# A change to a kernel

A Trainium2 kernel in Tile for eight cores. Each change is traced through the code before it is run; then its result is given, and at the end why.

## The inputs

From the reference program:

~~~python
D_MODEL = 1024
BATCH = 1
SEQ = 512
DEPTH = 2
GRID_W = 64
Q_BLOCK = 128
ROPE_THETA = 10000.0
EPS = 1e-6
N_HEADS_A = 8
N_KV_A = 2
GROUP_A = N_HEADS_A // N_KV_A
HEAD_DIM_A = 64
WIDTH_A = N_HEADS_A * HEAD_DIM_A
N_HEADS_B = 8
Q_LORA = 384
KV_LORA = 256
QK_NOPE = 64
QK_ROPE = 32
V_DIM_B = 64
WIDTH_B = N_HEADS_B * V_DIM_B
IN_SIZES = (WIDTH_A, N_KV_A * HEAD_DIM_A, N_KV_A * HEAD_DIM_A, Q_LORA, KV_LORA, QK_ROPE, D_MODEL, D_MODEL)
IN_COLS = sum(IN_SIZES)
N_MOD = 6
N_EXPERTS = 16
N_GROUPS = 4
EXPERTS_PER_GROUP = N_EXPERTS // N_GROUPS
TOP_K = 2
D_EXPERT = 512
MOE_BLOCK = 128
kernel_name = "hybrid_gqa_mla_grouped_moe_encoder"
_drawn_inputs = setup_float32
def setup_float32(seed: int = 0) -> dict:
    key = jax.random.key(0)
    ks = jax.random.split(key, 22)
    f32 = jnp.float32
    nrm = lambda k, shape, s: jax.random.normal(k, shape, f32) * s
    gain = lambda k, shape: 1.0 + 0.01 * jax.random.normal(k, shape, f32)
    return {
        "x": nrm(ks[0], (BATCH, SEQ, D_MODEL), 1.0),
        "c": nrm(ks[1], (BATCH, D_MODEL), 1.0),
        "w_ada": nrm(ks[2], (DEPTH, D_MODEL, N_MOD * D_MODEL), 0.5 * D_MODEL ** -0.5),
        "b_ada": nrm(ks[3], (DEPTH, N_MOD * D_MODEL), 0.01),
        "norm1": gain(ks[4], (DEPTH, D_MODEL)),
        "w_in": nrm(ks[5], (DEPTH, D_MODEL, IN_COLS), D_MODEL ** -0.5),
        "q_norm_a": gain(ks[6], (DEPTH, HEAD_DIM_A)),
        "k_norm_a": gain(ks[7], (DEPTH, HEAD_DIM_A)),
        "q_a_norm": gain(ks[8], (DEPTH, Q_LORA)),
        "kv_norm": gain(ks[9], (DEPTH, KV_LORA)),
        "w_q_b": nrm(ks[10], (DEPTH, Q_LORA, N_HEADS_B * (QK_NOPE + QK_ROPE)), Q_LORA ** -0.5),
        "w_kv_b": nrm(ks[11], (DEPTH, KV_LORA, N_HEADS_B * (QK_NOPE + V_DIM_B)), KV_LORA ** -0.5),
        "w_proj_a": nrm(ks[12], (DEPTH, WIDTH_A, D_MODEL), WIDTH_A ** -0.5),
        "w_proj_b": nrm(ks[13], (DEPTH, WIDTH_B, D_MODEL), WIDTH_B ** -0.5),
        "w_o": nrm(ks[14], (DEPTH, D_MODEL, D_MODEL), D_MODEL ** -0.5),
        "norm2": gain(ks[15], (DEPTH, D_MODEL)),
        "w_router": nrm(ks[16], (D_MODEL, N_EXPERTS), D_MODEL ** -0.5),
        "router_bias": nrm(ks[17], (N_EXPERTS,), 0.01),
        "w1": nrm(ks[18], (DEPTH, N_EXPERTS, D_MODEL, D_EXPERT), D_MODEL ** -0.5),
        "w3": nrm(ks[19], (DEPTH, N_EXPERTS, D_MODEL, D_EXPERT), D_MODEL ** -0.5),
        "w2": nrm(ks[20], (DEPTH, N_EXPERTS, D_EXPERT, D_MODEL), D_EXPERT ** -0.5),
        "norm_f": gain(ks[21], (D_MODEL,)),
    }
def setup_float32(seed=0):
    import zlib
    import numpy as np
    out = dict(_drawn_inputs(seed))
    spreads = {}
    factors = {'norm1': 5.885,
     'q_norm_a': 8.0,
     'k_norm_a': 8.0,
     'q_a_norm': 8.0,
     'kv_norm': 8.0,
     'norm_f': 5.486}
    for name, (base, spread) in spreads.items():
        noise = np.random.default_rng([zlib.crc32(name.encode()), seed]).standard_normal(out[name].shape)
        drawn = base * np.exp(spread * noise) if base else spread * noise
        out[name] = __import__('jax').numpy.asarray(drawn.astype(out[name].dtype))
    for name, factor in factors.items():
        out[name] = (out[name] * factor).astype(out[name].dtype)
    return out
def setup_inputs():
    return {k: jnp.asarray(v).astype(jnp.bfloat16) for k, v in setup_float32(0).items()}
~~~

## The kernel

This version passes the check below. Parts that the changes do not touch are left out, as marked.

~~~python
import numpy as np
import concourse.bass as bass
from concourse import mybir
BF, F16, F32, F32R = mybir.dt.bfloat16, mybir.dt.float16, mybir.dt.float32, mybir.dt.float32r
ALU, ACT, AX = mybir.AluOpType, mybir.ActivationFunctionType, mybir.AxisListType
G8 = [list(range(8))]
C8 = ("core_a", "core_b", "hbm")
EPS = 1e-6
def input_shard_spec():
    return {
        "x": (None, C8, None), "c": (None, C8), "w_ada": (None, C8, None),
        "w1": (None, C8, None, None), "w3": (None, C8, None, None), "w2": (None, C8, None, None),
    }
def rope_tables():
    row = np.repeat(np.arange(8, dtype=np.float32), 64)
    col = np.tile(np.arange(64, dtype=np.float32), 8)
    def cs(rot):
# ... lines 18 to 20 left out
        return np.cos(ang).T.astype(np.float32), np.sin(ang).T.astype(np.float32)
    ca, sa = cs(64)
    cb, sb = cs(32)
    ta = np.concatenate([ca, ca, -sa, sa], 0)
    tbr = np.concatenate([cb, cb, -sb, sb], 0)
    tb = np.concatenate([np.ones((64, 512), np.float32), tbr], 0) * np.float32(96.0 ** -0.5)
    tk = np.ascontiguousarray(tbr.reshape(64, 8, 64).transpose(1, 0, 2))
    return ta, tb.astype(np.float32), tk
def kernel(tc, ins, outs):
    nc = tc.nc
    out = outs[0]
    V, S, P, T, Y = nc.vector, nc.scalar, nc.gpsimd, nc.tensor, nc.sync
    ta_np, tb_np, tk_np = rope_tables()
    sel_np = np.zeros((8, 16, 2, 128), np.float32)
    for r in range(8):
        for j in range(2):
            sel_np[r, 2 * r + j, j, :] = 1.0
    d_ta = nc.inline_tensor(ta_np, name="ropea")
    d_tb = nc.inline_tensor(tb_np, name="ropeb")
    d_tk = nc.inline_tensor(tk_np, name="ropek")
    d_sel = nc.inline_tensor(sel_np, name="expsel")
    d_id = nc.inline_tensor(np.eye(128, dtype=np.float32), name="ident")
    pid = Y.partition_id()
    with tc.sbuf_pool(name="const", bufs=1) as cst, tc.sbuf_pool(name="wt", bufs=1) as wt, \
            tc.sbuf_pool(name="act", bufs=1) as act, tc.sbuf_pool(name="tmp", bufs=2) as tmp, \
# ... lines 46 to 132 stand in the diff
        V.tensor_copy(idh[:], id32[:])
        ones32 = cst.tile([128, 128], F32, name="ones32")
        V.memset(ones32[:], 1.0)
        ones = cst.tile([128, 128], F32R, name="ones")
        V.tensor_copy(ones[:], ones32[:])
        epsc = cst.tile([128, 1], F32, name="epsc")
# ... lines 139 to 147 stand in the diff
        rb32 = cst.tile([64, 16], F32, name="rb32")
        P.tensor_copy(rb32[:], rb[:])
        xT = act.tile([128, 8, 64], F32, name="xT")
        pt = bank((128, 8, 64), BF)
        for k in range(8):
            T.transpose(pt[:, k, :], xr[:, k * 128:(k + 1) * 128], idb[0:64, 0:64])
        V.tensor_copy(xT[:], pt[:])
        vec1 = cst.tile([128, 96], F32, name="vec1")
        pt = bank((128, 96), BF)
        T.transpose(pt[:], vr1[:], idb[0:96, 0:96])
        V.tensor_copy(vec1[:], pt[:])
        vec2 = cst.tile([128, 54], F32, name="vec2")
        pt = bank((128, 54), BF)
        T.transpose(pt[:], vr2[:], idb[0:54, 0:54])
        V.tensor_copy(vec2[:], pt[:])
        c32 = cst.tile([128, 1], F32, name="c32")
        V.tensor_copy(c32[:], crow[:])
        cth = cst.tile([128, 1], F32, name="cth")
        S.activation(cth[:], c32[:], ACT.Tanh, scale=0.5)
        cs = cst.tile([128, 1], F32, name="cs")
        V.scalar_tensor_tensor(cs[:], cth[:], 1.0, c32[:], ALU.add, ALU.mult)
        V.tensor_scalar(cs[:], cs[:], 0.5, None, ALU.mult)
        c2 = cst.tile([128, 2], F16, name="c2")
# ... lines 171 to 177 stand in the diff
                T.matmul(pm[:, j, :], wada[:, g // 48, (g % 48) * 128:(g % 48 + 1) * 128], c2[:], start=True, stop=True)
# ... lines 179 to 185 stand in the diff
        def mv(l, m):
            return mod[:, l * 48 + m * 8:l * 48 + m * 8 + 8]
        def norm_scale(nvec, sc, name):
            a = cst.tile([128, 8], F32, name=name)
            V.scalar_tensor_tensor(a[:], sc, 1.0, nvec, ALU.add, ALU.mult)
            return a
        def rstd_of(dst, src, inv_n):
            S.activation(dst, src, ACT.Ln, scale=inv_n, bias=epsc[:][0:dst.shape[0]])
            S.activation(dst, dst, ACT.Exp, scale=-0.5)
        def newton(r, v, inv_n, tag):
            t = tmp.tile([128, r.free_size()], F32, name="nw" + tag, tag=tag, bufs=5 if tag == "f2k" else 1)[0:r.shape[0]]
            if len(r.shape) == 3:
                t = t.rearrange("p (a b) -> p a b", a=r.shape[1])
            V.tensor_tensor(t, r, r, ALU.mult)
            V.tensor_tensor(t, t, v, ALU.mult)
# ... lines 201 to 206 stand in the diff
            for k in range(8):
                T.matmul(pb[:], ones[:], sq[:, k, :], start=(k == 0), stop=(k == 7))
            rs = tmp.tile([128, 64], F32, name="rs")
            rstd_of(rs[:], pb[:], 1.0 / 1024)
            h = tmp.tile([128, 8, 64], F32, name="hn")
            V.tensor_tensor(h[:], xT[:], rs[:][:, None, :].to_broadcast([128, 8, 64]), ALU.mult)
            for k in range(8):
                if B is None:
                    V.tensor_scalar(h[:, k, :], h[:, k, :], A[:, k:k + 1], None, ALU.mult)
# ... lines 216 to 223 stand in the diff
            h = layer_norm(A1, mv(l, 0))
            hl = act.tile([128, 2, 8, 64], F16, name="hl")
            V.tensor_copy(hl[:, 0], h[:])
# ... lines 227 to 233 stand in the diff
                for k in range(8):
                    for i in range(nt):
                        T.matmul(pl[0:m, s, :], w["lat"][:, k, s * 128:s * 128 + m], hl[:, i, k, :],
                                 start=(k == 0 and i == 0), stop=(k == 7 and i == nt - 1))
            FS, on = (F32, ones32) if two else (F32R, ones)
            sql = tmp.tile([128, 5, 64], F32, name="sql", bufs=1)[:].bitcast(FS)
            S.activation(sql, pl[:, 0:5, :], ACT.Square)
            latg = tmp.tile([128, 5, 64], F32, name="latg", bufs=1)
            for s in range(5):
                col = 44 + l * 3 + s if s < 3 else 50 + l * 2 + s - 3
                V.tensor_scalar(latg[:, s, :], pl[:, s, :], vec2[:, col:col + 1], None, ALU.mult)
            krp = tmp.tile([64, 64], F32, name="krp")
            V.tensor_tensor(krp[:], pl[0:64, 5, :], tkb[:], ALU.mult)
            pst = bank((128, 2, 64))
            for s in range(3):
                T.matmul(pst[:, 0, :], on[:], sql[:, s, :], start=(s == 0), stop=(s == 2))
            for s in range(2):
                T.matmul(pst[:, 1, :], on[:], sql[:, 3 + s, :], start=(s == 0), stop=(s == 1))
            rl = tmp.tile([128, 2, 64], F32, name="rl")
            S.activation(rl[:, 0, :], pst[:, 0, :], ACT.Ln, scale=1.0 / 384, bias=epsc[:])
            S.activation(rl[:, 1, :], pst[:, 1, :], ACT.Ln, scale=1.0 / 256, bias=epsc[:])
            S.activation(rl[:], rl[:], ACT.Exp, scale=-0.5)
            if two:
                newton(rl[:, 0], pst[:, 0], 1.0 / 384, "nwl")
                newton(rl[:, 1], pst[:, 1], 1.0 / 256, "nwl")
            V.tensor_tensor(latg[:, 0:3], latg[:, 0:3], rl[:, 0:1, :].to_broadcast([128, 3, 64]), ALU.mult)
            V.tensor_tensor(latg[:, 3:5], latg[:, 3:5], rl[:, 1:2, :].to_broadcast([128, 2, 64]), ALU.mult)
            ls = act.tile([128, 2, 6, 64], F16, name="ls")[:, 0:nt]
            P.memset(ls[0:64, :, 5, :], 0.0)
            kr = tmp.tile([32, 64], F32, name="kr")
            V.tensor_tensor(kr[:], krp[0:32], krp[32:64], ALU.add)
            V.tensor_copy(ls[:, 0, 0:5], latg[:])
            for q in (64, 96):
                V.tensor_copy(ls[q:q + 32, 0, 5, :], kr[:])
            if two:
                V.tensor_tensor(ls[:, 1, 0:5], latg[:], ls[:, 0, 0:5], ALU.subtract)
                krh = tmp.tile([32, 64], F16, name="krh")
                V.tensor_copy(krh[:], kr[:])
# ... lines 272 to 278 stand in the diff
                    for k in range(8):
                        T.matmul(b[:], wt_[:, k, :] if cols is None else wt_[:, k, cols, :], hT[i][:, k, :],
                                 start=(i == 0 and k == 0), stop=(i == nt - 1 and k == 7))
                return b
            def split(dst_hi, dst_lo, src):
# ... lines 284 to 326 stand in the diff
                for j in range(nt):
# ... lines 328 to 372 stand in the diff
                for k in range(3):
                    T.matmul(pqb[:], w["qb"][:, k, :], latT[:, i, k, :], start=(n == 0), stop=(n == 3 * nt - 1))
                    n += 1
            qb32 = tmp.tile([128, 512], F32, name="prk", tag="f2k", bufs=5)
            V.tensor_tensor(qb32[:], pqb[:], tb[:], ALU.mult)
            qb = [act.tile([128, 512], F16, name=f"qb{i}") for i in range(nt)]
            split(qb[0][:], qb[1][:] if two else None, qb32[:])
            pkb = bank((64, 512))
            n = 0
            for i in range(nt):
                for k in range(2):
                    T.matmul(pkb[:], w["kvb"][:, k, 0:64], latT[:, i, 3 + k, :], start=(n == 0), stop=(n == 2 * nt - 1))
                    n += 1
            kb = [act.tile([128, 512], F16, name=f"kb{i}") for i in range(nt)]
            split(kb[0][0:64], kb[1][0:64] if two else None, pkb[:])
            for i in range(nt):
                P.tensor_copy(kb[i][64:128], latT[64:128, i, 5, :])
            pvb = bank((128, 4, 64))
            for i in range(4):
                n = 0
                for j in range(nt):
                    for k in range(2):
# ... lines 395 to 419 stand in the diff
                for r in range(8):
                    for i in range(nt):
                        st = dict(start=(n == 0), stop=(n == 8 * nt - 1))
                        T.matmul(ya[:, m, :], w["p"][0:64, r, m * 128:(m + 1) * 128], orc[0:64, r, i, :], **st)
                        T.matmul(yb[:, m, :], w["p"][64:128, r, m * 128:(m + 1) * 128], orc[64:128, r, i, :], **st)
                        n += 1
            u = tmp.tile([128, 8, 64], F32, name="mu", tag="f2k", bufs=5)
            v = tmp.tile([128, 8, 64], F32, name="mvv", tag="f2k", bufs=5)
            V.scalar_tensor_tensor(u[:], gr[:, :, 0, :], 1.0, ya[:], ALU.add, ALU.mult)
            V.scalar_tensor_tensor(v[:], gr[:, :, 1, :], 1.0, yb[:], ALU.add, ALU.mult)
            V.tensor_tensor(u[:], u[:], v[:], ALU.add)
            mh = [act.tile([128, 8, 64], F16, name=f"mh{i}") for i in range(nt)]
            split(mh[0][:], mh[1][:] if two else None, u[:])
            g1 = cst.tile([128, 8], F32, name=f"g1_{l}")
            V.tensor_scalar(g1[:], mv(l, 2), 0.5, None, ALU.mult)
            po = bank((128, 8, 64))
            for m in range(8):
                n = 0
                for k in range(8):
                    for i in range(nt):
                        T.matmul(po[:, m, :], w["o"][:, k, m * 128:(m + 1) * 128], mh[i][:, k, :], start=(n == 0), stop=(n == 8 * nt - 1))
# ... lines 441 to 453 stand in the diff
            sm = lambda shape, nm: tmp.tile([64] + list(shape), F32, name="r_" + nm)
            sc = sm([16], "sc")
            S.activation(sc[:], pr[:], ACT.Tanh, scale=0.5)
            V.tensor_scalar(sc[:], sc[:], 0.5, 0.5, ALU.mult, ALU.add)
            bi = sm([4, 4], "bi")
            V.tensor_tensor(bi[:].rearrange("p g e -> p (g e)"), sc[:], rb32[:], ALU.add)
            hi, lo = sm([4, 2], "hi"), sm([4, 2], "lo")
            V.tensor_tensor(hi[:], bi[:, :, 0:2], bi[:, :, 2:4], ALU.max)
            V.tensor_tensor(lo[:], bi[:, :, 0:2], bi[:, :, 2:4], ALU.min)
            t1, s2, l2 = sm([4], "t1"), sm([4], "s2"), sm([4], "l2")
            V.tensor_tensor(t1[:], hi[:, :, 0], hi[:, :, 1], ALU.max)
# ... lines 465 to 467 left out
            V.tensor_tensor(t1[:], t1[:], s2[:], ALU.add)
            gm = sm([1], "gm")
            V.tensor_reduce(gm[:], t1[:], AX.X, ALU.max)
            pen = sm([4], "pen")
            V.tensor_scalar(pen[:], t1[:], gm[:], 1.0, ALU.is_ge, ALU.subtract)
            V.tensor_scalar(pen[:], pen[:], 1e9, None, ALU.mult)
            mk = sm([4, 4], "mk")
            V.tensor_tensor(mk[:], bi[:], pen[:][:, :, None].to_broadcast([64, 4, 4]), ALU.add)
# ... lines 476 to 479 left out
            V.scalar_tensor_tensor(gt[:], mk2, t8[:, 1:2], sc[:], ALU.is_ge, ALU.mult)
            gsum = sm([1], "gsum")
            V.tensor_reduce(gsum[:], gt[:], AX.X, ALU.add)
            V.reciprocal(gsum[:], gsum[:])
# ... lines 484 to 489 left out
            exch([(gT[:].rearrange("e (r t) -> e r t", t=64), gl[:], dict(repeat="R e t -> S e R t"))])
            ac = act.tile([128, 8, 512], F16, name="hT1")
            for e in range(2):
                w1, w3, _ = ew[e]
                pge = bank()
                T.matmul(pge[:], sel[:, e, :], gT[:], start=True, stop=True)
                gb = tmp.tile([128, 512], F32, name="gb", tag="f2k", bufs=5)
                S.activation(gb[:], pge[:], ACT.Copy)
                for m in range(4):
                    h1, h3 = bank(), bank()
                    for ww, hh in ((w1, h1), (w3, h3)):
                        for k in range(8):
                            T.matmul(hh[:], ww[:, k, m * 128:(m + 1) * 128], hT[:, k, :], start=(k == 0), stop=(k == 7))
                    th = tmp.tile([128, 512], F32, name="th", tag="f2k", bufs=5)
                    S.activation(th[:], h1[:], ACT.Tanh, scale=0.5)
                    V.scalar_tensor_tensor(th[:], th[:], 1.0, h1[:], ALU.add, ALU.mult)
                    V.tensor_tensor(th[:], th[:], gb[:], ALU.mult)
                    V.tensor_tensor(ac[:, e * 4 + m, :], th[:], h3[:], ALU.mult)
            ys = act.tile([128, 2, 6, 512], F16, name="latT")[:].rearrange("p i s t -> p (i s) t")[:, 0:8]
            for m in range(8):
                py = bank()
                for e in range(2):
                    for k in range(4):
                        T.matmul(py[:], ew[e][2][:, k, m * 128:(m + 1) * 128], ac[:, e * 4 + k, :], start=(e == 0 and k == 0), stop=(e == 1 and k == 3))
                if m % 2:
                    S.activation(ys[:, m, :], py[:], ACT.Copy)
# ... lines 516 to 536 stand in the diff
        tm = act.tile([64, 8, 128], BF, name="tm")
        pt = bank((64, 8, 128), BF)
        for k in range(8):
            T.transpose(pt[:, k, :], hb[:, k, :], idb[:])
        V.tensor_copy(tm[:], pt[:])
        og = wt.tile([128, 8, 1024], BF, name="wp")[0:64]
        exch([(og[:], tm[:].rearrange("p a b -> p (a b)"), dict(repeat="R p c -> S p R c"))])
        Y.dma_start(out=out[0].rearrange("(r t) d -> t r d", t=64), in_=og[:])
~~~

## The check

Each version is built for the chip and then run in the instruction-level simulator with its race detector on. The run must end, and the outputs must be finite and agree with the reference within bounds. A version can fail by a data race, a semaphore race, a deadlock, NaN or inf, wrong values, a read of memory that it has not written, or a refusal by the build. The simulator fills memory that was never written with NaN and refuses most reads of bytes that still belong to an earlier tile. Tile gives a tile its slot at its first write; tiles of one tag take their slots in the order in which the code first writes them, while other ready work may be reordered; a deadlock over slots is found when the kernel is built.

## Change 1, to the kernel above

~~~diff
--- before.py
+++ after.py
@@ -46,87 +46,97 @@
             tc.psum_pool(name="ps", bufs=8) as ps:
         def bank(shape=(128, 512), dt=F32):
             return ps.tile(list(shape), dt, name="bank", tag="bank")
-        def exch(pairs):
+        marks = {}
+        def exch(pairs, mark=None):
             with tc.collective(replica_groups=G8, shared_outs=[o for o, _, _ in pairs], sems=len(pairs)) as cc:
+                waits = []
                 for (o, i, kw), sem in zip(pairs, cc.sems):
-                    inc = cc.remote_dma_broadcast_einops(o, i, remote_sem=sem, **kw)
+                    waits.append((sem, cc.remote_dma_broadcast_einops(o, i, remote_sem=sem, **kw), o))
+                if mark:
+                    marks[mark] = cc.last_trigger
+                for sem, inc, o in waits:
                     cc.wait_inc(sem, inc, acquire=[o])
-        S.preload_act_table_set("natural_log_exp_and_others")
+        def load(dst, src, after=None, eng=None):
+            i = (eng or Y).dma_start(out=dst, in_=src)
+            if after:
+                tc.add_manual_dep(i.ins, marks[after].ins.name,
+                                  mybir.DependencyInfo(mybir.DependencyClass.Sync, mybir.DependencyReason.DATA))
+        LNEXP, EXPTANH = "natural_log_exp_and_others", "exp_and_others"
+        S.preload_act_table_set(EXPTANH)
         xr = cst.tile([64, 1024], BF, name="xr")
         Y.dma_start(out=xr[:], in_=ins["x"][0])
         crow = cst.tile([128, 1], BF, name="crow")
-        Y.dma_start(out=crow[:], in_=ins["c"].rearrange("o p -> p o"))
+        S.dma_start(out=crow[:], in_=ins["c"].rearrange("o p -> p o"))
         wada = wt.tile([128, 12288], BF, name="ex", bufs=2)[:].rearrange("p (l c) -> p l c", l=2)
         Y.dma_start(out=wada[:, 0, 0:2048], in_=ins["w_ada"][0, :, 0:2048])
         id32 = cst.tile([128, 128], F32, name="id32")
-        Y.dma_start(out=id32[:], in_=d_id[:, :])
+        S.dma_start(out=id32[:], in_=d_id[:, :])
         vr1 = cst.tile([96, 128], BF, name="vr1")
-        Y.dma_start(out=vr1[:], in_=ins["b_ada"].rearrange("l (m p) -> (l m) p", p=128))
+        S.dma_start(out=vr1[:], in_=ins["b_ada"].rearrange("l (m p) -> (l m) p", p=128))
         vr2 = cst.tile([54, 128], BF, name="vr2")
-        Y.dma_start(out=vr2[0:16], in_=ins["norm1"].rearrange("l (m p) -> (l m) p", p=128))
-        Y.dma_start(out=vr2[16:32], in_=ins["norm2"].rearrange("l (m p) -> (l m) p", p=128))
-        Y.dma_start(out=vr2[32:40], in_=ins["norm_f"].rearrange("(m p) -> m p", p=128))
+        S.dma_start(out=vr2[0:16], in_=ins["norm1"].rearrange("l (m p) -> (l m) p", p=128))
+        S.dma_start(out=vr2[16:32], in_=ins["norm2"].rearrange("l (m p) -> (l m) p", p=128))
+        S.dma_start(out=vr2[32:40], in_=ins["norm_f"].rearrange("(m p) -> m p", p=128))
         for j, nm in ((40, "q_norm_a"), (42, "k_norm_a")):
-            Y.dma_start(out=vr2[j:j + 2, 0:64], in_=ins[nm][:, :])
-            Y.dma_start(out=vr2[j:j + 2, 64:96], in_=ins[nm][:, 32:64])
-            Y.dma_start(out=vr2[j:j + 2, 96:128], in_=ins[nm][:, 0:32])
-        Y.dma_start(out=vr2[44:50], in_=ins["q_a_norm"].rearrange("l (m p) -> (l m) p", p=128))
-        Y.dma_start(out=vr2[50:54], in_=ins["kv_norm"].rearrange("l (m p) -> (l m) p", p=128))
+            S.dma_start(out=vr2[j:j + 2, 0:64], in_=ins[nm][:, :])
+            S.dma_start(out=vr2[j:j + 2, 64:96], in_=ins[nm][:, 32:64])
+            S.dma_start(out=vr2[j:j + 2, 96:128], in_=ins[nm][:, 0:32])
+        S.dma_start(out=vr2[44:50], in_=ins["q_a_norm"].rearrange("l (m p) -> (l m) p", p=128))
+        S.dma_start(out=vr2[50:54], in_=ins["kv_norm"].rearrange("l (m p) -> (l m) p", p=128))
         tkb = cst.tile([64, 64], F32, name="tkb")
         Y.dma_start(out=tkb[:], in_=d_tk[bass.ds(pid, 1)].rearrange("o p t -> p (o t)"))
         ta = cst.tile([128, 512], F32, name="ta")
-        Y.dma_start(out=ta[:], in_=d_ta[:, :])
         tb = cst.tile([128, 512], F32, name="tb")
-        Y.dma_start(out=tb[:], in_=d_tb[:, :])
         sel = cst.tile([16, 2, 128], F32, name="sel")
-        Y.dma_start(out=sel[:], in_=d_sel[bass.ds(pid, 1)].rearrange("o e j m -> e (o j) m"))
         wr = cst.tile([128, 8, 16], BF, name="wr")
-        Y.dma_start(out=wr[:], in_=ins["w_router"].rearrange("(k p) e -> p k e", p=128))
+        S.dma_start(out=wr[:], in_=ins["w_router"].rearrange("(k p) e -> p k e", p=128))
         rb = cst.tile([64, 16], BF, name="rb")
-        Y.dma_start(out=rb[:], in_=ins["router_bias"][None, :].to_broadcast([64, 16]))
-        def mixer_weights(l):
-            w = {}
+        S.dma_start(out=rb[:], in_=ins["router_bias"][None, :].to_broadcast([64, 16]))
+        def mixer_weights(l, part, after=None):
+            w = W[l]
             wi = ins["w_in"][l].rearrange("(k p) c -> p k c", p=128)
-            wl = w["lat"] = wt.tile([128, 8, 704], BF, name="wlat")
-            Y.dma_start(out=wl[:, :, 0:672], in_=wi[:, :, 768:1440])
-            P.tensor_copy(wl[:, :, 672:688], wl[:, :, 656:672])
-            P.tensor_copy(wl[:, :, 688:704], wl[:, :, 640:656])
-            wq = w["q"] = wt.tile([128, 8, 128], BF, name="wq")
-            Y.dma_start(out=wq[:, :, 0:64], in_=wi[:, :, bass.ds(pid * 64, 64)])
-            wk = w["k"] = wt.tile([128, 8, 128], BF, name="wk")
-            Y.dma_start(out=wk[:, :, 0:64], in_=wi[:, :, bass.ds((pid // 4) * 64 + 512, 64)])
-            for a in (wq, wk):
-                P.tensor_copy(a[:, :, 64:96], a[:, :, 32:64])
-                P.tensor_copy(a[:, :, 96:128], a[:, :, 0:32])
-            wv = w["v"] = wt.tile([128, 8, 64], BF, name="wv")
-            Y.dma_start(out=wv[:], in_=wi[:, :, bass.ds((pid // 4) * 64 + 640, 64)])
-            wg = w["g"] = wt.tile([128, 8, 2, 128], BF, name="wg")
-            Y.dma_start(out=wg[:, :, 0, :], in_=wi[:, :, bass.ds(pid * 128 + 1440, 128)])
-            Y.dma_start(out=wg[:, :, 1, :], in_=wi[:, :, bass.ds(pid * 128 + 2464, 128)])
-            wqb = w["qb"] = wt.tile([128, 3, 128], BF, name="wqb")
-            Y.dma_start(out=wqb[:, :, 0:96], in_=ins["w_q_b"][l].rearrange("(k p) c -> p k c", p=128)[:, :, bass.ds(pid * 96, 96)])
-            P.tensor_copy(wqb[:, :, 96:112], wqb[:, :, 80:96])
-            P.tensor_copy(wqb[:, :, 112:128], wqb[:, :, 64:80])
-            wkv = w["kvb"] = wt.tile([128, 2, 128], BF, name="wkv")
-            Y.dma_start(out=wkv[:], in_=ins["w_kv_b"][l].rearrange("(k p) c -> p k c", p=128)[:, :, bass.ds(pid * 128, 128)])
-            wp = w["p"] = wt.tile([128, 8, 1024], BF, name="wp")
-            Y.dma_start(out=wp[0:64], in_=ins["w_proj_a"][l].rearrange("(r p) c -> p r c", p=64))
-            Y.dma_start(out=wp[64:128], in_=ins["w_proj_b"][l].rearrange("(r p) c -> p r c", p=64))
-            wo = w["o"] = wt.tile([128, 8, 1024], BF, name="wo")
-            Y.dma_start(out=wo[:], in_=ins["w_o"][l].rearrange("(k p) c -> p k c", p=128))
-            return w
-        def expert_weights(l, e):
-            t = wt.tile([128, 12288], BF, name="ex", bufs=2)
-            a = t[:, 0:4096].rearrange("p (k c) -> p k c", k=8)
-            b = t[:, 4096:8192].rearrange("p (k c) -> p k c", k=8)
-            c = t[:, 8192:12288].rearrange("p (k c) -> p k c", k=4)
-            Y.dma_start(out=a, in_=ins["w1"][l, e].rearrange("(k p) c -> p k c", p=128))
-            Y.dma_start(out=b, in_=ins["w3"][l, e].rearrange("(k p) c -> p k c", p=128))
-            Y.dma_start(out=c, in_=ins["w2"][l, e].rearrange("(k p) c -> p k c", p=128))
-            return a, b, c
-        W0 = mixer_weights(0)
-        Y.dma_start(out=wada[:, 0, 2048:6144], in_=ins["w_ada"][0, :, 2048:6144])
-        Y.dma_start(out=wada[:, 1, :], in_=ins["w_ada"][1])
+            if part == 0:
+                wk = w["k"] = wt.tile([128, 8, 128], BF, name="wk")
+                load(wk[:, :, 0:64], wi[:, :, bass.ds((pid // 4) * 64 + 512, 64)], after)
+                wq = w["q"] = wt.tile([128, 8, 128], BF, name="wq")
+                load(wq[:, :, 0:64], wi[:, :, bass.ds(pid * 64, 64)], after)
+                wv = w["v"] = wt.tile([128, 8, 64], BF, name="wv")
+                load(wv[:], wi[:, :, bass.ds((pid // 4) * 64 + 640, 64)], after)
+                for a in (wk, wq):
+                    P.tensor_copy(a[:, :, 64:96], a[:, :, 32:64])
+                    P.tensor_copy(a[:, :, 96:128], a[:, :, 0:32])
+            if part == 1:
+                wl = w["lat"] = wt.tile([128, 8, 704], BF, name="wlat")
+                load(wl[:, :, 0:672], wi[:, :, 768:1440], after)
+                P.tensor_copy(wl[:, :, 672:688], wl[:, :, 656:672])
+                P.tensor_copy(wl[:, :, 688:704], wl[:, :, 640:656])
+            if part == 2:
+                wg = w["g"] = wt.tile([128, 8, 2, 128], BF, name="wg")
+                load(wg[:, :, 0, :], wi[:, :, bass.ds(pid * 128 + 1440, 128)], after)
+                wqb = w["qb"] = wt.tile([128, 3, 128], BF, name="wqb")
+                load(wqb[:, :, 0:96], ins["w_q_b"][l].rearrange("(k p) c -> p k c", p=128)[:, :, bass.ds(pid * 96, 96)], after)
+                wkv = w["kvb"] = wt.tile([128, 2, 128], BF, name="wkv")
+                load(wkv[:], ins["w_kv_b"][l].rearrange("(k p) c -> p k c", p=128)[:, :, bass.ds(pid * 128, 128)], after)
+                load(wg[:, :, 1, :], wi[:, :, bass.ds(pid * 128 + 2464, 128)], after)
+                P.tensor_copy(wqb[:, :, 96:112], wqb[:, :, 80:96])
+                P.tensor_copy(wqb[:, :, 112:128], wqb[:, :, 64:80])
+            if part == 3:
+                wp = w["p"] = wt.tile([128, 8, 1024], BF, name="wp")
+                load(wp[0:64], ins["w_proj_a"][l].rearrange("(r p) c -> p r c", p=64), after)
+                load(wp[64:128], ins["w_proj_b"][l].rearrange("(r p) c -> p r c", p=64), after)
+            if part == 4:
+                wo = w["o"] = wt.tile([128, 8, 1024], BF, name="wo")
+                for h in range(2):
+                    load(wo[:, 4 * h:4 * h + 4], ins["w_o"][l].rearrange("(k p) c -> p k c", p=128)[:, 4 * h:4 * h + 4], after)
+        def expert_weights(l, e, part, after=None):
+            if part == 0:
+                t = wt.tile([128, 12288], BF, name="ex", bufs=2)
+                EW[l][e] = (t[:, 0:4096].rearrange("p (k c) -> p k c", k=8), t[:, 4096:8192].rearrange("p (k c) -> p k c", k=8),
+                            t[:, 8192:12288].rearrange("p (k c) -> p k c", k=4))
+            load(EW[l][e][part], ins[("w1", "w3", "w2")[part]][l, e].rearrange("(k p) c -> p k c", p=128), after)
+        W, EW = [{}, {}], [{}, {}]
+        mixer_weights(0, 0)
+        load(ta[:], d_ta[:, :])
         idb = cst.tile([128, 128], BF, name="idb")
         V.tensor_copy(idb[:], id32[:])
         idh = cst.tile([128, 128], F16, name="idh")
@@ -139,9 +149,9 @@
         V.memset(epsc[:], EPS)
         vca = cst.tile([128, 4, 2, 128], F16, name="vca")
         vcb = cst.tile([128, 4, 2, 128], F16, name="vcb")
-        P.memset(vca[:, :, 0, 64:128], 1.0)
+        P.memset(vca[:, :, 0, 64:128], 0.0)
         P.memset(vca[:, :, 1, 64:128], 0.0)
-        P.memset(vcb[:, :, 0, 0:64], 1.0)
+        P.memset(vcb[:, :, 0, 0:64], 0.0)
         P.memset(vcb[:, :, 1, 0:64], 0.0)
         wr32 = cst.tile([128, 8, 16], F32, name="wr32")
         P.tensor_copy(wr32[:], wr[:])
@@ -171,7 +181,7 @@
         V.tensor_copy(c2[:, 0:1], cs[:])
         V.tensor_tensor(c2[:, 1:2], cs[:], c2[:, 0:1], ALU.subtract)
         mod = cst.tile([128, 96], F32, name="mod")
-        def mod_piece(l0, j0, n):
+        def mod_piece(l0, j0, n, mark=None):
             pm = bank((128, n, 2))
             for j in range(n):
                 g = l0 * 48 + j0 + j
@@ -179,7 +189,7 @@
             mp = cst.tile([128, n], F32, name=f"mp{l0}_{j0}")
             V.tensor_reduce(mp[:], pm[:], AX.X, ALU.add)
             mr = cst.tile([128, 8, n], F32, name=f"mr{l0}_{j0}")
-            exch([(mr[:], mp[:], dict(repeat="R p c -> S p R c"))])
+            exch([(mr[:], mp[:], dict(repeat="R p c -> S p R c"))], mark)
             g = l0 * 48 + j0
             V.tensor_reduce(mod[:, g:g + n], mr[:].rearrange("p r c -> p c r"), AX.X, ALU.add)
             V.tensor_tensor(mod[:, g:g + n], mod[:, g:g + n], vec1[:, g:g + n], ALU.add)
@@ -201,6 +211,7 @@
             V.tensor_scalar(t, t, -0.5 * inv_n, 1.5, ALU.mult, ALU.add)
             V.tensor_tensor(r, r, t, ALU.mult)
         def layer_norm(A, B):
+            S.preload_act_table_set(LNEXP)
             sq = tmp.tile([128, 8, 64], F32R, name="sq", bufs=1)
             S.activation(sq[:], xT[:], ACT.Square)
             pb = bank((128, 64))
@@ -216,8 +227,9 @@
                 else:
                     V.tensor_scalar(h[:, k, :], h[:, k, :], A[:, k:k + 1], B[:, k:k + 1], ALU.mult, ALU.add)
             return h
-        mod_piece(0, 0, 16)
-        def mixer(l, w):
+        mod_piece(0, 0, 16, "mod")
+        mixer_weights(0, 1, "mod")
+        def mixer(l, w, hook):
             two = l == 0
             nt = 2 if two else 1
             A1 = norm_scale(vec2[:, l * 8:l * 8 + 8], mv(l, 1), f"A1_{l}")
@@ -227,7 +239,8 @@
             if two:
                 V.tensor_tensor(hl[:, 1], h[:], hl[:, 0], ALU.subtract)
             hT = [act.tile([128, 8, 512], F16, name=f"hT{i}") for i in range(nt)]
-            exch([(hT[i][:].rearrange("p k (r t) -> p k r t", t=64), hl[:, i], dict(repeat="R p k t -> S p k R t")) for i in range(nt)])
+            exch([(hT[i][:].rearrange("p k (r t) -> p k r t", t=64), hl[:, i], dict(repeat="R p k t -> S p k R t")) for i in range(nt)], f"h{l}")
+            hook("h")
             pl = bank((128, 6, 64))
             for s in range(6):
                 m = 128 if s < 5 else 64
@@ -272,7 +285,8 @@
                 for q in (64, 96):
                     V.tensor_tensor(ls[q:q + 32, 1, 5, :], kr[:], krh[:], ALU.subtract)
             latT = act.tile([128, 2, 6, 512], F16, name="latT")[:, 0:nt]
-            exch([(latT[:].rearrange("p i s (r t) -> p i s r t", t=64), ls[:], dict(repeat="R p i s t -> S p i s R t"))])
+            exch([(latT[:].rearrange("p i s (r t) -> p i s r t", t=64), ls[:], dict(repeat="R p i s t -> S p i s R t"))], f"lat{l}")
+            hook("lat")
             def proj(wt_, cols=None):
                 b = bank()
                 for i in range(nt):
@@ -284,43 +298,44 @@
                 V.tensor_copy(dst_hi, src)
                 if two:
                     V.tensor_tensor(dst_lo, src, dst_hi, ALU.subtract)
+            def colbcast(cols, pairs):
+                b = bank()
+                for i in range(4):
+                    wv_ = tmp.tile([128, 128], F32, name="wcol")
+                    for (p0, p1, c) in pairs:
+                        V.tensor_scalar(wv_[:, p0:p1], ones32[:, p0:p1], cols[:, i, c:c + 1], None, ALU.mult)
+                    T.matmul(b[:, i * 128:(i + 1) * 128], wv_[:], id32[:], start=True, stop=True)
+                return b
+            def head_rstd(sq, name):
+                pst_ = bank((128, 4, 2))
+                for i in range(4):
+                    T.matmul(pst_[:, i, :], sq[:, i * 128:(i + 1) * 128], on[:, 0:2], start=True, stop=True)
+                r = tmp.tile([128, 4, 1], F32, name=name)
+                rstd_of(r[:], pst_[:, :, 0:1], 1.0 / 128)
+                if two:
+                    newton(r[:, :, 0], pst_[:, :, 0], 1.0 / 128, "nwq")
+                return r
             pk = proj(w["k"])
             sqk = tmp.tile([128, 512], F32, name="sqk", tag="f2k", bufs=5)[:].bitcast(FS)
             S.activation(sqk, pk[:], ACT.Square)
             prk = tmp.tile([128, 512], F32, name="prk", tag="f2k", bufs=5)
             V.scalar_tensor_tensor(prk[:], pk[:], vec2[:, 42 + l:43 + l], ta[:], ALU.mult, ALU.mult)
-            pks = bank()
-            T.matmul(pks[:], on[:], sqk, start=True, stop=True)
-            rk = tmp.tile([64, 512], F32, name="rk", tag="f2k", bufs=5)
-            rstd_of(rk[:], pks[0:64], 1.0 / 128)
-            if two:
-                newton(rk[:], pks[0:64], 1.0 / 128, "f2k")
+            pq = proj(w["q"])
+            rkc = head_rstd(sqk, "rkc")
             ks = tmp.tile([64, 512], F32, name="ks", tag="f2k", bufs=5)
             V.tensor_tensor(ks[:], prk[0:64], prk[64:128], ALU.add)
-            V.tensor_tensor(ks[:], ks[:], rk[:], ALU.mult)
+            sqq = tmp.tile([128, 512], F32, name="sqk", tag="f2k", bufs=5)[:].bitcast(FS)
+            S.activation(sqq, pq[:], ACT.Square)
+            prq = tmp.tile([128, 512], F32, name="prk", tag="f2k", bufs=5)
+            V.scalar_tensor_tensor(prq[:], pq[:], vec2[:, 40 + l:41 + l], ta[:], ALU.mult, ALU.mult)
+            rkb = colbcast(rkc, [(0, 64, 0)])
+            V.tensor_tensor(ks[:], ks[:], rkb[0:64], ALU.mult)
             kah = act.tile([128, 512], F16, name="kah")
             kal = act.tile([128, 512], F16, name="kal") if two else None
             split(kah[0:64], kal[0:64] if two else None, ks[:])
             if two:
                 P.tensor_copy(kah[64:128], kah[0:64])
                 P.tensor_copy(kal[64:128], kal[0:64])
-            pq = proj(w["q"])
-            sqq = tmp.tile([128, 512], F32, name="sqk", tag="f2k", bufs=5)[:].bitcast(FS)
-            S.activation(sqq, pq[:], ACT.Square)
-            prq = tmp.tile([128, 512], F32, name="prk", tag="f2k", bufs=5)
-            V.scalar_tensor_tensor(prq[:], pq[:], vec2[:, 40 + l:41 + l], ta[:], ALU.mult, ALU.mult)
-            pqs = bank((128, 4, 2))
-            for i in range(4):
-                T.matmul(pqs[:, i, :], sqq[:, i * 128:(i + 1) * 128], on[:, 0:2], start=True, stop=True)
-            rq = tmp.tile([128, 4], F32, name="rq")
-            rstd_of(rq[:], pqs[:, :, 0], 1.0 / 128)
-            if two:
-                newton(rq[:], pqs[:, :, 0], 1.0 / 128, "nwq")
-            V.tensor_scalar(rq[:], rq[:], 0.125, None, ALU.mult)
-            qs = tmp.tile([64, 512], F32, name="ks", tag="f2k", bufs=5)
-            V.tensor_tensor(qs[:], prq[0:64], prq[64:128], ALU.add)
-            qa = act.tile([128, 512], F16, name="qa")
-            split(qa[0:64], qa[64:128], qs[:])
             pv = bank((128, 4, 64))
             for i in range(4):
                 n = 0
@@ -328,45 +343,18 @@
                     for k in range(8):
                         T.matmul(pv[:, i, :], hT[j][:, k, i * 128:(i + 1) * 128], w["v"][:, k, :], start=(n == 0), stop=(n == 8 * nt - 1))
                         n += 1
+            rqc = head_rstd(sqq, "rqc")
+            rq = tmp.tile([128, 4], F32, name="rq")
+            V.tensor_scalar(rq[:], rqc[:, :, 0], 0.125, None, ALU.mult)
+            qs = tmp.tile([64, 512], F32, name="ks", tag="f2k", bufs=5)
+            V.tensor_tensor(qs[:], prq[0:64], prq[64:128], ALU.add)
+            qa = act.tile([128, 512], F16, name="qa")
+            split(qa[0:64], qa[64:128], qs[:])
             split(vca[:, :, 0, 0:64], vca[:, :, 1, 0:64], pv[:])
-            osd = act.tile([128, 2, 512], F16, name="osd")[:, 0:nt]
-            def attention(hh, score, scale_bias, vc):
-                O = bank()
-                for i in range(4):
-                    s = bank()
-                    score(s, i)
-                    nb, sc = scale_bias(s, i)
-                    p = tmp.tile([128, 512], F16, name="pexp")
-                    S.activation(p[:], s[:], ACT.Exp, bias=nb, scale=sc)
-                    pt = bank((128, 4, 128), F16)
-                    for j in range(4):
-                        T.transpose(pt[:, j, :], p[:, j * 128:(j + 1) * 128], idh[:])
-                    pT = tmp.tile([128, 4, 128], F16, name="pT")
-                    V.tensor_copy(pT[:], pt[:])
-                    n = 0
-                    for j in range(4):
-                        for t in range(nt):
-                            T.matmul(O[:, i * 128:(i + 1) * 128], vc[:, j, t, :], pT[:, j, :], start=(n == 0), stop=(n == 4 * nt - 1))
-                            n += 1
-                o0, s0 = (0, 64) if hh == 0 else (64, 0)
-                ri = tmp.tile([128, 512], F32, name="ri", tag="f2k", bufs=5)
-                S.activation(ri[o0:o0 + 64], O[s0:s0 + 64], ACT.Ln)
-                S.activation(ri[o0:o0 + 64], ri[o0:o0 + 64], ACT.Exp, scale=-1.0)
-                V.tensor_tensor(ri[o0:o0 + 64], O[o0:o0 + 64], ri[o0:o0 + 64], ALU.mult)
-                split(osd[o0:o0 + 64, 0, :], osd[o0:o0 + 64, 1, :] if two else None, ri[o0:o0 + 64])
-            def score_a(s, i):
-                if two:
-                    T.matmul(s[:], qa[:, i * 128:(i + 1) * 128], kah[:], start=True, stop=False)
-                    T.matmul(s[:], qa[:, i * 128:(i + 1) * 128], kal[:], start=False, stop=True)
-                else:
-                    T.matmul(s[:], qa[0:64, i * 128:(i + 1) * 128], kah[0:64], start=True, stop=True)
-            def sb_a(s, i):
-                m = tmp.tile([128, 1], F32, name="mx")
-                V.tensor_reduce(m[:], s[:], AX.X, ALU.max)
-                nb = tmp.tile([128, 1], F32, name="nb")
-                V.scalar_tensor_tensor(nb[:], m[:], -1.0, rq[:, i:i + 1], ALU.mult, ALU.mult)
-                return nb[:], rq[:, i:i + 1]
-            attention(0, score_a, sb_a, vca)
+            gsr = act.tile([128, 8, 8, 64], F16, name="gsr")[:].rearrange("p a b t -> p (a b t)").bitcast(F32)
+            gs = gsr[:, 0:1024].rearrange("p (c t) -> p c t", c=2)
+            gr = gsr[:, 1024:2048].rearrange("p (r c t) -> p r c t", r=8, c=2)
+            pg0 = proj(w["g"], 0)
             pqb = bank()
             n = 0
             for i in range(nt):
@@ -395,25 +383,71 @@
                         T.matmul(pvb[:, i, :], latT[:, j, 3 + k, i * 128:(i + 1) * 128], w["kvb"][:, k, 64:128], start=(n == 0), stop=(n == 2 * nt - 1))
                         n += 1
             split(vcb[:, :, 0, 64:128], vcb[:, :, 1, 64:128], pvb[:])
-            def score_b(s, i):
+            pg1 = proj(w["g"], 1)
+            S.preload_act_table_set(EXPTANH)
+            for c, b in enumerate((pg0, pg1)):
+                S.activation(gs[:, c, :], b[:], ACT.Tanh, scale=0.5)
+            exch([(gr, gs, dict(rearrange="R p c (S t) -> S p R c t"))])
+            osd = act.tile([128, 2, 512], F16, name="osd")[:, 0:nt]
+            sums = tmp.tile([128, 4, 2], F32, name="sums")
+            st_, pp, pts = {}, {}, {}
+            O = []
+            def unit_s(u):
+                hh, i = u // 4, u % 4
                 q = slice(i * 128, (i + 1) * 128)
-                pr = [(0, 0), (1, 0), (0, 1)] if two else [(0, 0)]
-                for n, (a, b) in enumerate(pr):
-                    T.matmul(s[:], qb[a][:, q], kb[b][:], start=(n == 0), stop=(n == len(pr) - 1))
-            def sb_b(s, i):
-                m = tmp.tile([128, 1], F32, name="mx")
-                V.tensor_reduce(m[:], s[:], AX.X, ALU.max, negate=True)
-                return m[:], 1.0
-            attention(1, score_b, sb_b, vcb)
-            gsr = act.tile([128, 8, 8, 64], F16, name="gsr")[:].rearrange("p a b t -> p (a b t)").bitcast(F32)
-            gs = gsr[:, 0:1024].rearrange("p (c t) -> p c t", c=2)
-            for c in range(2):
-                b = proj(w["g"], c)
-                S.activation(gs[:, c, :], b[:], ACT.Tanh, scale=0.5)
-            gr = gsr[:, 1024:2048].rearrange("p (r c t) -> p r c t", r=8, c=2)
-            exch([(gr[:], gs[:], dict(rearrange="R p c (S t) -> S p R c t"))])
+                b = st_[u] = bank()
+                if hh == 0 and two:
+                    ops = [(qa[:, q], kah[:]), (qa[:, q], kal[:])]
+                elif hh == 0:
+                    ops = [(qa[0:64, q], kah[0:64])]
+                else:
+                    ops = [(qb[a][:, q], kb[c][:]) for a, c in ([(0, 0), (1, 0), (0, 1)] if two else [(0, 0)])]
+                for n, (a, c) in enumerate(ops):
+                    T.matmul(b[:], a, c, start=(n == 0), stop=(n == len(ops) - 1))
+                m = tmp.tile([128, 1], F32, name="mx", bufs=4)
+                V.tensor_reduce(m[:], b[:], AX.X, ALU.max, negate=True)
+                sc = 1.0
+                if hh == 0:
+                    sc = rq[:, i:i + 1]
+                    m2 = tmp.tile([128, 1], F32, name="nb", bufs=4)
+                    V.tensor_tensor(m2[:], m[:], sc, ALU.mult)
+                    m = m2
+                p = pp[u] = tmp.tile([128, 512], F16, name="pexp", bufs=3)
+                S.activation(p[:], b[:], ACT.Exp, bias=m[:], scale=sc, accum_out=sums[:, i, hh:hh + 1])
+            def unit_t(u):
+                pt = bank((128, 4, 128), F16)
+                for j in range(4):
+                    T.transpose(pt[:, j, :], pp[u][:, j * 128:(j + 1) * 128], idh[:])
+                t = pts[u] = tmp.tile([128, 4, 128], F16, name="pT")
+                V.tensor_copy(t[:], pt[:])
+            def unit_v(u):
+                hh, i = u // 4, u % 4
+                if u == 0:
+                    O.append(bank())
+                vc = (vca, vcb)[hh]
+                n = 0
+                for j in range(4):
+                    for t in range(nt):
+                        T.matmul(O[0][:, i * 128:(i + 1) * 128], vc[:, j, t, :], pts[u][:, j, :],
+                                 start=(hh == 0 and n == 0), stop=(hh == 1 and n == 4 * nt - 1), skip_group_check=True)
+                        n += 1
+            for u in range(10):
+                if u < 8:
+                    unit_s(u)
+                if 1 <= u < 9:
+                    unit_t(u - 1)
+                if u >= 2:
+                    unit_v(u - 2)
+            rs_ = tmp.tile([128, 4, 2], F32, name="rsum")
+            V.reciprocal(rs_[:], sums[:])
+            rb_ = colbcast(rs_, [(0, 64, 0), (64, 128, 1)])
+            rbs = tmp.tile([128, 512], F32, name="ri", tag="f2k", bufs=5)
+            S.activation(rbs[:], rb_[:], ACT.Copy)
+            V.tensor_tensor(rbs[:], O[0][:], rbs[:], ALU.mult)
+            split(osd[:, 0, :], osd[:, 1, :] if two else None, rbs[:])
             orc = act.tile([128, 8, 2, 64], F16, name="orc")[:, :, 0:nt]
-            exch([(orc[:], osd[:], dict(rearrange="R p i (S t) -> S p R i t"))])
+            exch([(orc[:], osd[:], dict(rearrange="R p i (S t) -> S p R i t"))], f"o{l}")
+            hook("o")
             ya, yb = bank((128, 8, 64)), bank((128, 8, 64))
             for m in range(8):
                 n = 0
@@ -441,13 +475,15 @@
                         n += 1
             for m in range(8):
                 V.scalar_tensor_tensor(xT[:, m, :], po[:, m, :], g1[:, m:m + 1], xT[:, m, :], ALU.mult, ALU.add)
-        def moe(l, ew):
+        def moe(l, ew, hook):
             A2 = norm_scale(vec2[:, 16 + l * 8:24 + l * 8], mv(l, 4), f"A2_{l}")
             h = layer_norm(A2, mv(l, 3))
             hl = act.tile([128, 2, 8, 64], F16, name="hl")
             V.tensor_copy(hl[:, 0], h[:])
             hT = act.tile([128, 8, 512], F16, name="hT0")
-            exch([(hT[:].rearrange("p k (r t) -> p k r t", t=64), hl[:, 0], dict(repeat="R p k t -> S p k R t"))])
+            exch([(hT[:].rearrange("p k (r t) -> p k r t", t=64), hl[:, 0], dict(repeat="R p k t -> S p k R t"))], f"h2{l}")
+            hook("h2")
+            S.preload_act_table_set(EXPTANH)
             pr = bank((64, 16))
             for k in range(8):
                 T.matmul(pr[:], h[:, k, :], wr32[:, k, :], start=(k == 0), stop=(k == 7))
@@ -516,21 +552,53 @@
                 else:
                     V.tensor_copy(ys[:, m, :], py[:])
             yr = act.tile([128, 8, 8, 64], F16, name="gsr")
-            exch([(yr[:], ys[:], dict(rearrange="R p k (S t) -> S p R k t"))])
+            exch([(yr[:], ys[:], dict(rearrange="R p k (S t) -> S p R k t"))], f"y{l}")
+            hook("y")
             pz = bank((128, 8, 64))
             for r in range(8):
                 T.matmul(pz[:], idh[:], yr[:, r], start=(r == 0), stop=(r == 7))
             g2 = mv(l, 5)
             for m in range(8):
                 V.scalar_tensor_tensor(xT[:, m, :], pz[:, m, :], g2[:, m:m + 1], xT[:, m, :], ALU.mult, ALU.add)
-        E0 = [expert_weights(0, e) for e in range(2)]
-        mod_piece(0, 16, 80)
-        mixer(0, W0)
-        W1 = mixer_weights(1)
-        moe(0, E0)
-        E1 = [expert_weights(1, e) for e in range(2)]
-        mixer(1, W1)
-        moe(1, E1)
+        def hooks(l, after):
+            tag = after + str(l)
+            def do(n):
+                if l == 0 and n == "h":
+                    load(tb[:], d_tb[:, :], tag)
+                    mixer_weights(0, 2, tag)
+                if l == 0 and n == "lat":
+                    load(wada[:, 0, 2048:6144], ins["w_ada"][0, :, 2048:6144], tag)
+                    load(wada[:, 1, 0:3072], ins["w_ada"][1, :, 0:3072], tag)
+                    load(wada[:, 1, 3072:6144], ins["w_ada"][1, :, 3072:6144], tag)
+                    mixer_weights(0, 3, tag)
+                    mixer_weights(0, 4, tag)
+                    load(sel[:], d_sel[bass.ds(pid, 1)].rearrange("o e j m -> e (o j) m"), tag)
+                    expert_weights(0, 0, 0, tag)
+                if l == 0 and n == "o":
+                    expert_weights(0, 0, 1, tag)
+                    expert_weights(0, 0, 2, tag)
+                    mod_piece(0, 16, 80)
+                if l == 0 and n == "h2":
+                    for p in range(3):
+                        expert_weights(0, 1, p, tag)
+                    for p in range(4):
+                        mixer_weights(1, p, tag)
+                if l == 0 and n == "y":
+                    pass
+                if l == 1 and n == "h":
+                    mixer_weights(1, 4, tag)
+                if l == 1 and n == "lat":
+                    for e in range(2):
+                        for p in range(2):
+                            expert_weights(1, e, p, tag)
+                if l == 1 and n == "o":
+                    for e in range(2):
+                        expert_weights(1, e, 2, tag)
+            do(after)
+        mixer(0, W[0], lambda n: hooks(0, n))
+        moe(0, EW[0], lambda n: hooks(0, n))
+        mixer(1, W[1], lambda n: hooks(1, n))
+        moe(1, EW[1], lambda n: hooks(1, n))
         hf = layer_norm(vec2[:, 32:40], None)
         hb = act.tile([128, 8, 64], BF, name="hb")
         V.tensor_copy(hb[:], hf[:])
~~~

### Trace

1. The hunks in order.
 - Setup: `exch` gains `mark` and records `cc.last_trigger`; `load` adds a Sync dependency on a marked trigger; small loads move from `Y` to `S`; `mixer_weights` and `expert_weights` split into parts (tags `wk`, `wq`, `wv`, `wlat`, `wg`, `wqb`, `wkv`, `wp`, `wo`, `ex`).
 - `vca` and `vcb`: the ones columns become 0.0.
 - `mod_piece` takes a mark; `layer_norm` preloads a table set.
 - `mixer` takes hooks; `colbcast` and `head_rstd` are new (tags `wcol`, `rkc`, `rqc`).
 - k, q and gate work is reordered; `pg0`, `pg1` come before attention.
 - Attention becomes `unit_s`, `unit_t`, `unit_v` over one shared bank `O[0]`, with sums from `accum_out`.
 - `moe` gets hooks; the driver is replaced by `hooks`.

2. `exch`: all broadcasts of `pairs` are now issued before the waits. Each wait keeps its own sem: `waits.append((sem, ..., o))` pairs one increment with one sem. For `hT` in layer 0 there are two pairs and `sems=len(pairs)` gives two sems, so neither wait can be met by the other's increments. `marks[mark]` is set before any `load(..., after)` that names it: `mod_piece(0, 0, 16, "mod")` precedes `mixer_weights(0, 1, "mod")`, and `f"h{l}"`, `f"lat{l}"`, `f"o{l}"`, `f"h2{l}"` and `f"y{l}"` match `after + str(l)`. Closed.

3. Weights: does each get its bytes before the first read? `k`, `q`, `v` of layer 0 come from part 0 up front, `lat` from part 1, `g`, `qb`, `kvb` from part 2 at hook "h", `p` and `o` at hook "lat". `tb` loads at "h", before `qb32` reads it; `sel` at "lat", before `moe`. Layer 1 parts 0 to 3 come at "h2" of layer 0 and part 4 at "h" of layer 1, before `po`. Every name has a writer earlier in code order.

4. Tag `ex`, two slots: `wada` takes one, expert (0,0) the second at "lat". Expert (0,1) is first written at "h2", after `mod_piece(0, 16, 80)` at hook "o" has read `wada`. The wait for `wada`'s slot therefore hangs only on matmuls earlier in the code. Layer 1's experts follow the reads in `moe(0)`. No cycle appears here.

5. Later columns of `mod`: `mod_piece(0, 16, 80)` runs inside hook "o", before `g1` reads `mv(l, 2)` (columns 16 to 23). `A1` and `mv(0, 0)` need only columns 0 to 15, from the first piece. Its bank holds 80*2*4 = 640 bytes, under 2 KiB.

6. `colbcast`: its lines are
 `wv_ = tmp.tile([128, 128], F32, name="wcol")`,
 `V.tensor_scalar(wv_[:, p0:p1], ones32[:, p0:p1], cols[:, i, c:c + 1], None, ALU.mult)`,
 `T.matmul(b[:, i * 128:(i + 1) * 128], wv_[:], id32[:], start=True, stop=True)`.
 The first call is `rkb = colbcast(rkc, [(0, 64, 0)])`. Trip i=0: a fresh tile, VectorE writes columns 0 to 63 and nothing else. The matmul then takes `wv_[:]`, all 128 columns, as its stationary operand. Question: does anything write columns 64 to 127? `pairs` has the one entry (0, 64, 0); no memset of `wcol` exists in the function; the tile is local to the loop. So 64*4 = 256 bytes in each of 128 partitions are read unwritten.

7. The same on later trips. With `bufs=2`, trips 0 and 1 fill two slots; trips 2 and 3 reuse them, and again only columns 0 to 63 are written. Does the use of `rkb[0:64]` save it? The output is lhsT.T @ rhs, so columns 64 to 127 of `wv_` reach only PSUM rows 64 to 127, which `V.tensor_tensor(ks[:], ks[:], rkb[0:64], ALU.mult)` does not read. The result is thus untouched by the garbage, but the read itself takes place in the matmul, on never-written bytes. In layer 1 the slots were last filled by `colbcast(rs_, [(0, 64, 0), (64, 128, 1)])`, so columns 64 to 127 then hold an earlier tile's bytes, and the simulator refuses such a read. That second call covers all 128 columns and is sound by itself.

8. `head_rstd`: `pst_` is [128, 4, 2] and all four slices are written; `r` is [128, 4, 1]; `newton(r[:, :, 0], pst_[:, :, 0], ...)` keeps 2-D shapes with one PSUM input per op. Closed. `f2k` slots: `sqk`, `prk`, `ks`, `sqq`, `prq` fill five; the sixth, `qs`, needs one of their slots to be free, and `sqk`'s last reader `rkc` comes earlier. Closed.

9. Attention slots: `unit_s(u)` writes `pexp` (3 slots) and `unit_t(u-1)` reads it one trip later; `pT` (2 slots) is written at trip u for unit u-1 and the slot's earlier reader, `unit_v(u-3)`, ran on trip u-1. Banks: `O[0]` stays live, and each unit takes two that are freed by its Exp and its copy. No deadlock. `sums` is written in all eight cells before `V.reciprocal`.

10. `O[0]` accumulation: `start=(hh == 0 and n == 0)`. Units 0 to 3 each issue a start, into columns 0, 128, 256 and 384 of one bank. The Trainium skill's PSUM page says a `first_mm` matmul clears the written bits of the whole 2 KiB bank on the quadrants it writes, keeping the data. So unit 3's start clears the bits of columns 0 to 383. Unit 4 (hh=1, i=0) has no start: its first matmul meets clear bits and overwrites columns 0 to 127. Now `vcb[:, :, 0, 0:64]` is 0.0, so rows 0 to 63, which held head A's output, become zero. Units 5 and 6 do the same to columns 128 to 383. Unit 7 alone accumulates properly, its bits being still set. Head A is lost for 384 of the 512 tokens: finite but wrong values. `skip_group_check=True` suggests that a group check is switched off here.

11. Weighing. Two faults are certain on every schedule. The `wcol` read is met first: `rkb` is computed in layer 0 before attention starts, and each of its four matmuls reads 64 unwritten columns. The `O[0]` overwrite comes later and would give wrong values if the run got there. The NaN from the first would stay in rows that nobody reads, so the fault to expect is the read itself, not a NaN in an output. The forecast is a refused read of unwritten bytes in `colbcast`.

Verdict before the run: it reads memory that it has not written, or goes out of bounds (chance of passing: 2 in 100).

### Result

The version was refused by the build.

~~~text
ValueError: Not enough space for pool "tmp" with 29.15625 kb per partition, max_allocated=0 in MemoryType.SB. There was 27.53125 kb per partition left
Pool allocated at kernel.py:55
~~~

## Trying a fix

The message says pool `tmp` needs 29.15625 kb per partition, but 27.53125 kb was left: 1.625 kb too much. The change adds 2432 bytes: `wcol` 2 x 512, a third `pexp` slot 1024, `rkc`, `rqc`, `sums`, `rsum` 64 each padded, `mx` and `nb` 64 more each. The `wcol` line and `bufs=3` are the bulk. A repair has to free 1664 bytes. `hn` holds 2 x 2048 bytes, yet each norm's `h` is read before the next norm starts, so one slot serves and the new pipeline keeps its slots. Steps 6 and 7 name the unwritten `wcol` columns: the first `colbcast` call must fill all 128. Step 10 names the repeated starts in `O[0]`: only unit 0 may start the bank, so that head B adds to head A.

~~~diff
--- before.py
+++ after.py
@@ -220,5 +220,5 @@
             rs = tmp.tile([128, 64], F32, name="rs")
             rstd_of(rs[:], pb[:], 1.0 / 1024)
-            h = tmp.tile([128, 8, 64], F32, name="hn")
+            h = tmp.tile([128, 8, 64], F32, name="hn", bufs=1)
             V.tensor_tensor(h[:], xT[:], rs[:][:, None, :].to_broadcast([128, 8, 64]), ALU.mult)
             for k in range(8):
@@ -329,5 +329,5 @@
             prq = tmp.tile([128, 512], F32, name="prk", tag="f2k", bufs=5)
             V.scalar_tensor_tensor(prq[:], pq[:], vec2[:, 40 + l:41 + l], ta[:], ALU.mult, ALU.mult)
-            rkb = colbcast(rkc, [(0, 64, 0)])
+            rkb = colbcast(rkc, [(0, 128, 0)])
             V.tensor_tensor(ks[:], ks[:], rkb[0:64], ALU.mult)
             kah = act.tile([128, 512], F16, name="kah")
@@ -430,5 +430,5 @@
                     for t in range(nt):
                         T.matmul(O[0][:, i * 128:(i + 1) * 128], vc[:, j, t, :], pts[u][:, j, :],
-                                 start=(hh == 0 and n == 0), stop=(hh == 1 and n == 4 * nt - 1), skip_group_check=True)
+                                 start=(u == 0 and n == 0), stop=(hh == 1 and n == 4 * nt - 1), skip_group_check=True)
                         n += 1
             for u in range(10):
~~~

One `hn` slot frees 2048 bytes: 27.15625 kb against 27.53125 kb. Its reuse waits only on earlier reads, so no slot cycle arises. `wcol` is fully written on each trip. After unit 0's start, units 1 to 3 overwrite on clear bits and units 4 to 7 accumulate. The risk left is a fault that the refusal hid: the moved weight loads, the marked triggers or the bank order. A pass is likelier than not. Chance of passing: 77 in 100.

The patched version passed the check.

The pass confirms that the patched set builds and gives right values; no hunk was tested alone, and the patched version was not run on a chip. It cures the shortage and gives up the second `hn` slot, so successive norms cannot overlap there. "the first `colbcast` call must fill all 128" is false: narrowing both the stationary operand and the output of that call's matmuls to 64 would do too. "only unit 0 may start the bank" is too strict as well: on trn2 a VectorE memset of the bank to 0.0 with no start on any of these matmuls gives the same sums. `skip_group_check=True` stays; going by its name, no group check guards these groups.

## Why change 1 failed

The slot rule decides: in a pool each tag reserves its `bufs` slots at its largest tile, whether or not the code ever fills them together, and the build must place the whole pool. Before the change `tmp` needed 27424 bytes and had 768 to spare. The removed `rk` sat in the shared tag `f2k`, whose five slots stay, so its removal gave nothing back.

On a chip. The build refuses this version, so no program exists and nothing reaches a chip.

The trace in hindsight. No step added up SBUF. Step 1 mentioned `wcol`, `rkc` and `rqc` but not the new `bufs=3` and `bufs=4`, and steps 8 and 9 treated slots as an ordering matter. It was assumed that the larger `tmp` pool would still fit.

The printed `tmp` tags come to 29664 bytes; the other 192 are likely `t8` (2 x 32) and `gt` (2 x 64) in the left-out router lines. How much room the other pools leave rests partly on left-out lines too, but growth of more than 2 KiB was reason to name a refusal by the build as a risk.

Step 11's ranking is false for the same reason: a refusal by the build precedes any read. The faults of steps 6 and 10, the unwritten half of `wcol` and the cleared bits in `O[0]`, follow from the code and from the PSUM rule that step 10 names, but this build never reached them, and no run shows either alone. The patched version has neither.

To carry over. When a change adds a pool tag, raises `bufs` or enlarges a tag's largest tile, add the padded bytes of every slot to what the pool already holds and compare the sum with the room left. A removed tile gives nothing back while its tag keeps its slot count and its largest tile. Here about 2.4 KiB of growth met 768 bytes of slack.
